# A change to a kernel

A Trainium2 kernel in raw Bass. Each change is traced through the code before it is run; then its result is given, and at the end why.

## The inputs

From the reference program:

~~~python
D_MODEL = 1024
BATCH = 1
SEQ = 512
DEPTH = 2
GRID_W = 64
CTX_LEN = 256
HEAD_DIM = 64
ROPE_THETA = 10000.0
Q_BLOCK = 128
RMS_EPS = 1e-6
H_A = 8
NOPE_A = 64
ROPE_A = 32
V_A = 64
Q_LORA = 384
KV_LORA = 256
H_B = 8
KV_B = 2
G_B = H_B // KV_B
AB_IN = Q_LORA + KV_LORA + ROPE_A + H_B * HEAD_DIM + 2 * KV_B * HEAD_DIM
AB_OUT = H_A * V_A + H_B * HEAD_DIM
H_C = 16
WIN_R = 8
WIN_C = 16
C_WIDTH = H_C * HEAD_DIM
N_GROUPS = 4
EXPERTS_PER_GROUP = 8
N_EXPERTS = N_GROUPS * EXPERTS_PER_GROUP
TOP_K = 2
D_EXPERT = 512
MOE_BLOCK = 128
N_EVEN = (DEPTH + 1) // 2
N_ODD = DEPTH // 2
RET_HEADS = 4
RET_HEAD_DIM = 128
RET_CHUNK = 128
DSA_HEADS = 8
DSA_HEAD_DIM = 64
DSA_PATTERNS = ((128, 1), (512, 4), (2048, 16))
DSA_BLOCK = 128
T5_BUCKETS = 32
T5_MAX_DIST = 2048
MLSTM_HEADS = 4
MLSTM_HEAD_DIM = 256
MLSTM_CHUNK = 128
MLSTM_CONV = 4
D_FF = 2816
FFN_CONV = 3
LN_EPS = 1e-5
DEEPNORM_ALPHA = (2.0 * DEPTH) ** 0.25
DEEPNORM_BETA = (8.0 * DEPTH) ** -0.25
N_ODD_2 = DEPTH // 2
def setup_inputs(seed=0):
    out = dict(first_inputs(seed))
    for name, value in second_inputs(seed + 1).items():
        if name != "x":
            out[name + "_2"] = value
    return out
def setup_inputs(seed=0):
    import zlib
    import numpy as np
    out = dict(_drawn_inputs(seed))
    spreads = {}
    factors = {'norm_mix': 2.919,
     'mla_q_norm': 5.634,
     'mla_kv_norm': 3.095,
     'gqa_q_norm': 6.619,
     'gqa_k_norm': 6.248,
     'na_rpb': 8.0,
     'moe_b_rg': 8.0,
     'moe_b_re': 4.073,
     'rel_bias_2': 6.45,
     'odd_conv_w_2': 5.348,
     'ffn_conv_b_2': 8.0}
    for name, (base, spread) in spreads.items():
        noise = np.random.default_rng([zlib.crc32(name.encode()), seed]).standard_normal(out[name].shape)
        drawn = base * np.exp(spread * noise) if base else spread * noise
        out[name] = __import__('jax').numpy.asarray(drawn.astype(out[name].dtype))
    for name, factor in factors.items():
        out[name] = (out[name] * factor).astype(out[name].dtype)
    return out
~~~

## The kernel

This version passes the check below. Parts that the changes do not touch are left out, as marked.

~~~python
import math
from contextlib import ExitStack
import numpy as np
import concourse.bass as bass
from concourse import mybir
F32 = mybir.dt.float32
F32R = mybir.dt.float32r
I32 = mybir.dt.int32
ACT = mybir.ActivationFunctionType
ALU = mybir.AluOpType
AX = mybir.AxisListType
PART = 128
BANK = 512
D = 1024
DC = D // PART
CTX, SEQ = 256, 512
TOK = CTX + SEQ
CTX_T, SEQ_T, TOK_T = CTX // PART, SEQ // PART, TOK // PART
LAT = slice(CTX, TOK)
DEPTH = 2
# ... lines 21 to 26 left out
H_C, WIN_R, WIN_C = 16, 8, 16
REL_R, REL_C = 2 * WIN_R - 1, 2 * WIN_C - 1
BAND_ROWS = PART
N_GROUPS, PER_GROUP, N_EXPERTS, D_EXPERT = 4, 8, 32, 512
EC = D_EXPERT // PART
SLOTS = 128
# ... lines 33 to 38 left out
FC = D_FF // PART
# ... lines 40 to 64 left out
    return np.repeat(ang.T, 2, axis=0).astype(np.float32)
# ... lines 66 to 121 left out
    def __init__(self, n, src, dst, gain, bias, sums, size, gated=None):
        self.gated = gated
        self.n, self.src, self.dst, self.gain, self.bias, self.sums, self.inv_n = n, src, dst, gain, bias, sums, 1.0 / size
class Load:
    def __init__(self, slot, source, ring, after):
        self.slot, self.source, self.ring, self.after = slot, source, ring, after
class Ready:
    def __init__(self, ahead):
        self.ahead, self.ring, self.after = ahead, None, None
class Product:
    def __init__(self, operands, shape, take, load, engine, finish):
        self.operands, self.shape, self.take, self.load, self.engine, self.finish = operands, shape, take, load, engine, finish
# ... lines 134 to 147 left out
        self.eng, self.sem, self.n = eng, sem, 0
# ... lines 149 to 163 left out
    def sem(name):
        sems.append(nc.alloc_semaphore(f"{tag}_{name}"))
        return sems[-1]
    return sb, ps, sem
def load_stage(nc, A, K, P):
    with ExitStack() as ctx:
        sb, ps, sem = scope(nc, ctx, "load")
# ... lines 171 to 173 left out
        const_in, tokens_in, rows_in = sem("const_in"), sem("tokens_in"), sem("rows_in")
# ... lines 175 to 258 left out
def conditioning_stage(nc, A, P):
    SLABS = 6 * D // BANK
    SLOTS_IN = 4
    TURNS = SLABS // SLOTS_IN
    with ExitStack() as ctx:
        sb, ps, sem = scope(nc, ctx, "ada")
        slab = [sb(f"slab{s}", [PART, DC, BANK]) for s in range(SLOTS_IN)]
        rows = sb("rows", [2, DEPTH, 6 * D])
        acc = [ps(f"acc{s}", [2, BANK]) for s in range(SLOTS_IN)]
# ... lines 268 to 321 left out
def norm_stage(nc, P, tag, jobs, eps, center=False, ahead=None):
    C = max(len(j.src) for j in jobs)
    with ExitStack() as ctx:
        sb, ps, sem = scope(nc, ctx, tag)
# ... lines 326 to 392 left out
def modulate_jobs(P, l, which, spans):
    return [NormJob(
        n=t.stop - t.start,
        src=[P.x[:, c, t] for c in range(DC)],
# ... lines 397 to 407 left out
    def __init__(self, slab, operands, shape, take, engine=None, finish=None):
        self.slab, self.operands, self.shape, self.take, self.engine, self.finish = slab, operands, shape, take, engine, finish
def split_stage(nc, P, tag, x, slabs, products, first, engines=("act", "dve"), banks=8):
    n_x = x.shape[-1]
    with ExitStack() as ctx:
        sb, ps, sem = scope(nc, ctx, tag)
# ... lines 414 to 431 left out
        def result(n):
# ... lines 433 to 499 left out
def product_stage(nc, P, tag, loads, products, engines=("act", "dve"), banks=8, ahead=None):
    with ExitStack() as ctx:
        sb, ps, sem = scope(nc, ctx, tag)
# ... lines 503 to 524 left out
        def result(n):
# ... lines 526 to 557 left out
        if "dve" in engines:
            @block.vector
            def _(dve):
                link = Link(dve, step)
                for n, p in enumerate(products):
                    if engine_of[n] == "dve":
                        dve.wait_ge(ready, n + 1)
                        p.take("dve", result(n), link).then_inc(taken["dve"], 1)
# ... lines 566 to 589 left out
def wide(t):
# ... lines 591 to 593 left out
def rope_stage(nc, P, tag, K, items, spread=None, also=None):
    with ExitStack() as ctx:
        sb, ps, sem = scope(nc, ctx, tag)
# ... lines 597 to 631 left out
        if spread:
            @block.scalar
            def _(act):
                act.wait_ge(rotated, len(items))
                for src, dst in spread:
                    nc.scalar.activation(dst, src, ACT.Copy).then_inc(copied, 1)
# ... lines 638 to 640 left out
        self.before = 0
# ... lines 642 to 650 left out
def attention_stage(nc, P, tag, runs, groups, n_keys, ahead=None):
# ... lines 652 to 662 left out
    with ExitStack() as ctx:
        sb, ps, sem = scope(nc, ctx, tag)
# ... lines 665 to 710 left out
        def _(pe):
            pe.sem_inc(turned_ready, 2)
# ... lines 713 to 725 left out
            def body(run, i, after, j):
# ... lines 727 to 750 left out
                for u in range(U):
# ... lines 752 to 755 left out
                    if waiting is not None:
# ... lines 757 to 767 left out
        def _(act):
            act.sem_inc(turned_taken, 1)
            act.sem_inc(mixed_taken, 2)
            if not biased:
                act.sem_inc(scores_free, 2)
            def exponent(run, i, u):
# ... lines 774 to 779 left out
                src = raised[u % 2] if biased else scores[u % 2]
# ... lines 781 to 783 left out
                if not biased:
                    act.wait_ge(exp_ready, n_tile + 1)
                    act.sem_inc(scores_free, 1)
            def body(run, i, after, j):
                n_turn = i + run.before
                def copy_turned(u):
# ... lines 790 to 793 left out
                    nc.scalar.activation(probs_t[s][g][:, 0:keys // PART, t * PART:(t + 1) * PART],
                                         turned[:, 0:keys].rearrange("p (c q) -> p c q", q=PART), ACT.Copy).then_inc(turned_taken, 1)
                def take(m):
# ... lines 797 to 799 left out
                    nc.scalar.activation(run.out(i, s, groups[g].tiles[0][0], n), mixed[m % 2][s * HEAD:(s + 1) * HEAD, 0:n],
                                         ACT.Copy).then_inc(mixed_taken, 1)
# ... lines 802 to 818 left out
        def _(dve):
            if biased:
                dve.sem_inc(scores_free, 2)
            dve.sem_inc(probs_ready, 2)
            def find_top(run, i, u):
# ... lines 824 to 828 left out
                src = scores[u % 2]
                if biased:
                    dve.wait_ge(probs_ready, n_turn * U + u + 1)
                    src = raised[u % 2]
# ... lines 833 to 843 left out
                    dve.sem_inc(scores_free, 1)
                nc.vector.tensor_reduce(top[:, u % 2:u % 2 + 1], src[:, 0:keys], AX.X, ALU.max, negate=True).then_inc(top_ready, 1)
# ... lines 846 to 861 left out
            for run in runs:
                for s in range(2):
                    if run.halves:
                        nc.vector.memset(run.q[s][run.own(1 - s), :], 0.0).then_inc(cleared, 1)
                    else:
                        dve.sem_inc(cleared, 1)
# ... lines 868 to 961 left out
        P.o = P.h
# ... lines 963 to 989 left out
    split_stage(nc, P, tag, o, slabs, products, first, engines=("dve",))
def extra_blocks(n_tok):
    return (2 * n_tok - 2) // SLOTS
BLOCKS_MAX = N_EXPERTS + extra_blocks(TOK)
def expert_stage(nc, A, K, P, l, first_tok):
    n_tok = TOK - first_tok
    NT = n_tok // PART
    EXTRA = extra_blocks(n_tok)
    BLOCKS = N_EXPERTS + EXTRA
    LOGITS = N_GROUPS + N_EXPERTS
    tag = f"moe{l}"
    with ExitStack() as ctx:
        sb, _, sem = scope(nc, ctx, tag)
        w_gate = [sb(f"w_gate{s}", [PART, DC, D_EXPERT]) for s in range(2)]
        w_up = [sb(f"w_up{s}", [PART, DC, D_EXPERT]) for s in range(2)]
        w_down = [sb(f"w_down{s}", [PART, EC, D]) for s in range(2)]
        slot_token = sb("slot_token", [SLOTS, BLOCKS], I32)
        row_of = sb("row_of", [PART, NT, 2], I32)
        weight = sb("weight", [PART, NT, 2])
        extra_expert = sb("extra_expert", [PART, EXTRA], I32)
        n_extra = sb("n_extra", [PART, 1], I32)
        wide_in = [sem(f"wide_in{s}") for s in range(2)]
        down_in = [sem(f"down_in{s}") for s in range(2)]
        def expert_weights(sp, s, e):
            sp.dma_start(w_gate[s][:], A["moe_w_gate"][l, e].rearrange("a (p c) n -> p (a c) n", c=DC)).then_inc(wide_in[s], 16)
            sp.dma_start(w_up[s][:], A["moe_w_up"][l, e].rearrange("a (p c) n -> p (a c) n", c=DC)).then_inc(wide_in[s], 16)
        def route():
            with ExitStack() as ctx:
# ... lines 1018 to 1029 left out
                before = sb("before", [PART, NT + 1, N_EXPERTS])
# ... lines 1031 to 1056 left out
                def _(sp):
# ... lines 1058 to 1060 left out
                    sp.dma_start(b_route[:, N_GROUPS:], A["moe_b_re"][l:l + 1, :].to_broadcast([PART, N_EXPERTS])).then_inc(consts_in, 16)
                    for name, t in (("earlier", earlier), ("count", count), ("token", token)):
                        sp.dma_start(t[:], K[name]).then_inc(consts_in, 16)
                    for t in range(NT):
                        sp.wait_ge(rows_act, t + 1)
                        sp.wait_ge(rows_dve, t + 1)
                        sp.dma_start(P.h_dram[t * PART:(t + 1) * PART, :], h_rows[:, t % ROWS]).then_inc(rows_out[t % ROWS], 16)
                    for s in range(2):
                        expert_weights(sp, s, bass.ds(s, 1))
                        sp.dma_start(w_down[s][:], rows_of(A["moe_w_down"][l, s])).then_inc(down_in[s], 16)
# ... lines 1071 to 1109 left out
                def _(act):
                    for t in range(NT):
# ... lines 1112 to 1114 left out
                        nc.scalar.activation(h_rows[:, t % ROWS, 0:BANK], turned[t % 2][:, 0:BANK], ACT.Copy).then_inc(rows_act, 1)
# ... lines 1116 to 1120 left out
                def _(dve):
                    for t in range(NT):
# ... lines 1123 to 1125 left out
                        nc.vector.tensor_copy(h_rows[:, t % ROWS, BANK:D], turned[t % 2][:, BANK:D]).then_inc(rows_dve, 1)
# ... lines 1127 to 1148 left out
                    first_largest(open_e[:], N_EXPERTS, 0, chosen[:, 0])
                    link(V.scalar_tensor_tensor(open_e[:], chosen[:, 0], 4 * MASKED, open_e[:], ALU.mult, ALU.add))
                    first_largest(open_e[:], N_EXPERTS, 1, chosen[:, 1])
# ... lines 1152 to 1166 left out
                    link(V.tensor_scalar(extra_of[:], counts, float(SLOTS), None, ALU.is_gt))
                    for j in range(2, (n_tok - 1) // SLOTS + 1):
                        link(V.scalar_tensor_tensor(extra_of[:], counts, float(SLOTS * j), extra_of[:], ALU.is_gt, ALU.add))
                    link(V.tensor_tensor_scan(blocks_after[:], P.ones[:, 0:N_EXPERTS], extra_of[:], 0.0, ALU.mult, ALU.add))
                    link(V.tensor_tensor(blocks_before[:], blocks_after[:], extra_of[:], ALU.subtract))
                    link(V.tensor_copy(n_extra[:], blocks_after[:, N_EXPERTS - 1:N_EXPERTS]))
                    link(V.tensor_tensor(ended[:], count[:, 0:EXTRA].unsqueeze(2).to_broadcast([PART, EXTRA, N_EXPERTS]),
                                         blocks_after[:].unsqueeze(1).to_broadcast([PART, EXTRA, N_EXPERTS]), ALU.is_ge))
                    link(V.tensor_reduce(extra_f[:], ended[:], AX.X, ALU.add))
                    link(V.tensor_scalar(extra_expert[:], extra_f[:], float(N_EXPERTS - 1), None, ALU.min))
                    for j in range(2):
                        link(V.tensor_tensor(work[:], chosen[:, j], ranks[:], ALU.mult))
                        link(V.tensor_reduce(rank[:, j, :], work[:], AX.X, ALU.add))
                        link(V.tensor_scalar(turn[:, j, :], rank[:, j, :], float(SLOTS), None, ALU.is_ge))
                        for m in range(2, (n_tok - 1) // SLOTS + 1):
                            link(V.scalar_tensor_tensor(turn[:, j, :], rank[:, j, :], float(SLOTS * m), turn[:, j, :], ALU.is_ge, ALU.add))
                        link(V.scalar_tensor_tensor(place[:, j, :], turn[:, j, :], -float(SLOTS), rank[:, j, :], ALU.mult, ALU.add))
                        link(V.tensor_tensor(work[:], chosen[:, j], blocks_before[:].unsqueeze(1).to_broadcast([PART, NT, N_EXPERTS]), ALU.mult))
                        link(V.tensor_reduce(block_of[:, j, :], work[:], AX.X, ALU.add))
                        link(V.scalar_tensor_tensor(block_of[:, j, :], block_of[:, j, :], float(N_EXPERTS - 1), turn[:, j, :], ALU.add, ALU.add))
                        link(V.tensor_tensor(block_of[:, j, :], block_of[:, j, :], index[:, j, :], ALU.subtract))
                        link(V.tensor_scalar(more[:, j, :], turn[:, j, :], 0.0, None, ALU.is_gt))
                        link(V.tensor_tensor(more[:, j, :], more[:, j, :], block_of[:, j, :], ALU.mult))
                        link(V.tensor_tensor(block_of[:, j, :], more[:, j, :], index[:, j, :], ALU.add))
                        link(V.scalar_tensor_tensor(row_of[:, :, j], block_of[:, j, :], float(SLOTS), place[:, j, :], ALU.mult, ALU.add))
                        dve.sem_inc(placed, 1)
                        for t in range(NT):
                            V.tensor_scalar(slot_hot[:, j, t, :], count[:, 0:SLOTS], place[:, j, t:t + 1], None, ALU.is_equal).then_inc(hot_ready, 1)
                    dve.wait_ge(slots_ready, 1)
                    V.tensor_copy(slot_token[:], slot_ps).then_inc(slots_taken, 1)
                    dve.wait_ge(slots_taken, 1)
        def blocks_run():
            with ExitStack() as ctx:
                sb, ps, sem = scope(nc, ctx, tag + "b")
                rows_in = [sb(f"rows_in{s}", [SLOTS, D]) for s in range(2)]
                token_now = [sb(f"token_now{s}", [SLOTS, 1], I32) for s in range(2)]
                feats = [sb(f"feats{s}", [PART, DC, SLOTS]) for s in range(2)]
                silu = [sb(f"silu{s}", [PART, EC, SLOTS]) for s in range(2)]
                hidden = [sb(f"hidden{s}", [PART, EC, SLOTS]) for s in range(2)]
                result = [sb(f"result{s}", [SLOTS, D]) for s in range(2)]
                HALF = DC // 2
                turned_lo, turned_hi = (ps(n, [PART, HALF, PART])[:, :, 0:SLOTS] for n in ("turned_lo", "turned_hi"))
                gate_ps = [ps(f"gate_ps{s}", [PART, EC, PART])[:, :, 0:SLOTS] for s in range(2)]
                up_ps = [ps(f"up_ps{s}", [PART, EC, PART])[:, :, 0:SLOTS] for s in range(2)]
                result_ps = ps("result_ps", [SLOTS, D])
                index_ready, index_seen = sem("index_ready"), sem("index_seen")
# ... lines 1213 to 1219 stand in the diff
                    by_chunk = rows_in[s][:].rearrange("t (p c) -> t c p", c=DC)
# ... lines 1221 to 1232 stand in the diff
                        for f in range(EC):
# ... lines 1234 to 1239 stand in the diff
                    def _(sp):
                        with sp.Fori(1, PAIRS) as i:
                            for s in range(2):
                                sp.wait_ge(wide_done, i * 2 + s - 1)
                                expert_weights(sp, s, bass.ds(i * 2 + s, 1))
# ... lines 1245 to 1250 stand in the diff
                            nc.gpsimd.tensor_copy(token_now[s][:], slot_token[:, s:s + 1]).then_inc(index_ready, 1)
                            pool.wait_ge(index_ready, s + 1)
                            nc.gpsimd.indirect_dma_start(rows_in[s][:], None, P.h_dram[0:n_tok, :],
                                                         bass.IndirectOffsetOnAxis(ap=token_now[s][:], axis=0)).then_inc(gathered[s], 16)
                        with pool.Fori(0, PAIRS) as i:
                            for s in range(2):
                                pool.wait_ge(turned_ready, i * 2 + s + 1)
                                nc.gpsimd.tensor_copy(token_now[s][:], slot_token[:, bass.ds(i * 2 + s + 2, 1)]).then_inc(index_ready, 1)
                                pool.wait_ge(index_ready, i * 2 + s + 3)
                                pool.sem_inc(index_seen, 1)
                                nc.gpsimd.indirect_dma_start(rows_in[s][:], None, P.h_dram[0:n_tok, :],
                                                             bass.IndirectOffsetOnAxis(ap=token_now[s][:], axis=0)).then_inc(gathered[s], 16)
                        for s in range(2):
                            pool.wait_ge(gathered[s], PAIRS * 16 + 16)
                    @block.tensor
                    def _(pe):
                        pe.wait_ge(gathered[0], 16)
                        turn_rows(0).then_inc(turned_ready, 1)
                        with pe.Fori(0, PAIRS) as i:
                            for s in range(2):
                                e = i * 2 + s
# ... lines 1272 to 1278 stand in the diff
                                pe.wait_ge(hidden_ready, e + 1)
                                pe.wait_ge(result_act, e + 1)
                                pe.wait_ge(result_dve, e + 1)
                                down_products(s).then_inc(result_ready, 1)
                    @block.scalar
                    def _(act):
                        act.sem_inc(result_act, 1)
                        for s in range(2):
                            act.sem_inc(stored[s], 16)
                        act.wait_ge(turned_ready, 1)
                        nc.scalar.activation(feats[0][:, 0:HALF, :], turned_lo, ACT.Copy).then_inc(feats_act, 1)
# ... lines 1290 to 1296 stand in the diff
                                act.wait_ge(result_ready, e + 1)
                                act.wait_ge(stored[s], i * 16 + 16)
                                nc.scalar.activation(result[s][:, 0:BANK], result_ps[:, 0:BANK], ACT.Copy).then_inc(result_act, 1)
                                act.wait_ge(result_act, e + 2)
                                act.wait_ge(result_dve, e + 2)
                                act.dma_start(P.y_dram[bass.ds(e * SLOTS, SLOTS), :], result[s][:]).then_inc(stored[s], 16)
                        for s in range(2):
                            act.wait_ge(stored[s], PAIRS * 16 + 16)
                    @block.vector
                    def _(dve):
                        dve.sem_inc(result_dve, 1)
                        dve.wait_ge(turned_ready, 1)
                        nc.vector.tensor_copy(feats[0][:, HALF:DC, :], turned_hi).then_inc(feats_dve, 1)
                        with dve.Fori(0, PAIRS) as i:
# ... lines 1311 to 1316 stand in the diff
                                dve.wait_ge(result_ready, e + 1)
                                dve.wait_ge(stored[s], i * 16 + 16)
# ... lines 1319 to 1390 stand in the diff
                picked = [[sb(f"picked{n}{j}", [PART, D]) for j in range(2)] for n in range(2)]
                mixed = [sb(f"mixed{n}", [PART, D]) for n in range(2)]
                row_now = sb("row_now", [PART, NT, 2, 1], I32)
                turned = [ps(f"turned{n}", [PART, DC, PART]) for n in range(2)]
                picked_in = [P.pool_sems[l][3 + n] for n in range(2)]
                halved, mixed_ready, turned_ready, added = sem("halved"), sem("mixed_ready"), sem("turned_ready"), sem("added")
                block = ctx.enter_context(nc.Block())
                @block.gpsimd
                def _(pool):
                    for t in range(NT):
                        if t >= 2:
                            pool.wait_ge(mixed_ready, t - 1)
                        for j in range(2):
                            nc.gpsimd.indirect_dma_start(picked[t % 2][j][:], None, P.y_dram[0:BLOCKS * SLOTS, :],
                                                         bass.IndirectOffsetOnAxis(ap=row_of[:, t, j:j + 1], axis=0)).then_inc(picked_in[t % 2], 16)
                @block.tensor
                def _(pe):
                    for t in range(NT):
                        pe.wait_ge(mixed_ready, t + 1)
                        if t >= 2:
                            pe.wait_ge(added, (t - 1) * DC)
                        for c in range(DC):
                            last = nc.tensor.transpose(turned[t % 2][:, c, :], mixed[t % 2][:, c * PART:(c + 1) * PART], P.ident[:])
                        last.then_inc(turned_ready, 1)
                @block.vector
                def _(dve):
                    def mix(t):
                        dve.wait_ge(picked_in[t % 2], 32 * (t // 2 + 1))
                        if t >= 2:
                            dve.wait_ge(turned_ready, t - 1)
# ... lines 1421 to 1436 left out
        probe(nc, f"route{l}", [slot_token[:], row_of[:], weight[:], extra_expert[:], n_extra[:]])
        blocks_run()
        combine()
def clear_rows(P, sp):
    cols = P.zero.shape[-1]
    zero = P.zero[0:SLOTS].unsqueeze(1).to_broadcast([SLOTS, D // cols, cols])
    for b in range(N_EXPERTS, BLOCKS_MAX):
        sp.dma_start(P.y_dram[b * SLOTS:(b + 1) * SLOTS, :].rearrange("p (a b) -> p a b", b=cols), zero).then_inc(P.rows_cleared, 16)
CLEARED = 16 * (BLOCKS_MAX - N_EXPERTS)
# ... lines 1446 to 1450 left out
        sb, ps, sem = scope(nc, ctx, tag)
# ... lines 1452 to 1479 left out
def neighbourhood_mixer(nc, A, K, P, q, first, ahead):
    with ExitStack() as ctx:
# ... lines 1482 to 1485 left out
        for n in range(3 * D // HALF_SLAB):
            part, at = divmod(n, D // HALF_SLAB)
# ... lines 1488 to 1492 left out
            elif part == 1:
                feature_slab(nc, products, n, lambda j, at=at: k[:, 2 * at + j, :], wide(TOK))
# ... lines 1495 to 1526 left out
        HALF = H_C // 2
        for part in range(2):
            with ExitStack() as low:
                sb, _, _ = scope(nc, low, f"win{part}")
                table = sb("table", [PART, GRID_W, HALF, REL_R - 1])
                window_tables(nc, A, K, P, f"tab{part}", rpb_cols, slice(part * HALF, (part + 1) * HALF), table)
                pair0 = part * HALF // 2
                def source(i, s):
                    return (q[s * HEAD:(s + 1) * HEAD, bass.ds(i + pair0, 1), :],
                            v[:, :, bass.ds((i + pair0) * 2 * HEAD + s * HEAD, HEAD)])
                def keys(i, s):
                    return k[:, bass.ds(i + pair0, 1), :]
                def out(i, s, q0, n):
                    return q[s * HEAD:(s + 1) * HEAD, bass.ds(i + pair0, 1), q0:q0 + n]
                def bias(i, s, t):
                    j0 = REL_R // 2 - 1 - 2 * t
                    rows = table[:, :, bass.ds(i * 2 + s, 1), j0:j0 + ROWS].rearrange("p c a r -> p (a r) c")
                    return [(0, CTX, None), (CTX, SEQ, rows)]
                attention_stage(nc, P, f"attn_n{part}", [HeadPairs(PART, True, HALF // 2, source, keys, out, bias)], groups, TOK,
# ... lines 1546 to 1557 left out
def retention_stage(nc, K, P, q, k, v, y):
    with ExitStack() as ctx:
        sb, ps, sem = scope(nc, ctx, "ret")
# ... lines 1561 to 1563 left out
        acc = [ps(f"acc{n}", [PART, BANK]) for n in range(2)]
# ... lines 1565 to 1601 left out
        def _(act):
            for h in range(RET_H):
                act.wait_ge(acc_ready, (h + 1) * SEQ_T)
                nc.scalar.activation(y[:, h, :], acc[h % 2][:], ACT.Copy).then_inc(taken, 1)
def distance_tables(nc, A, K, P, table):
    SPAN = SEQ + PART
    with ExitStack() as ctx:
        sb, ps, sem = scope(nc, ctx, "dist")
# ... lines 1610 to 1612 left out
        acc = [ps(f"acc{n}", [PART, 2, BANK]) for n in range(2)]
# ... lines 1614 to 1642 left out
        def _(dve):
# ... lines 1644 to 1646 left out
            for h in range(DSA_H):
# ... lines 1648 to 1650 left out
                nc.vector.tensor_copy(rows[h % 2][:], acc[h % 2][:].rearrange("p b n -> p (b n)")[:, 0:SPAN]).then_inc(rows_ready, 1)
# ... lines 1652 to 1707 left out
        sb, ps, sem = scope(nc, ctx, "gates")
# ... lines 1709 to 1767 left out
def memory_stage(nc, K, P, q, k, v, gate_o, key_log, minus_top, floor, ahead):
    DCH = ML_D // PART
    with ExitStack() as ctx:
        sb, ps, sem = scope(nc, ctx, "mem")
# ... lines 1772 to 1778 left out
        acc = [[ps(f"acc{n}{e}", [PART, BANK]) for e in range(DCH + 1)] for n in range(2)]
        future_in, masked_ready, decay_ready, scores_ready = sem("future_in"), sem("masked_ready"), sem("decay_ready"), sem("scores_ready")
        weighted_ready, acc_ready, step, done = sem("weighted_ready"), sem("acc_ready"), sem("step"), sem("done")
# ... lines 1782 to 1788 left out
        def _(pe):
# ... lines 1790 to 1798 left out
            for n in range(N):
# ... lines 1800 to 1803 left out
                if h >= 2 and b == 0:
                    pe.wait_ge(done, (h - 1) * DCH)
# ... lines 1806 to 1822 left out
        def _(dve):
# ... lines 1824 to 1832 left out
            for n in range(N):
# ... lines 1834 to 1842 left out
                if b == SEQ_T - 1:
# ... lines 1844 to 1847 left out
                    for e in range(DCH):
                        link(V.tensor_tensor(part[e][:], acc[h % 2][e][:], size[:], ALU.mult))
                        V.tensor_tensor(P.o[:, h * DCH + e, LAT], part[e][:], gate_o[:, h * DCH + e, :], ALU.mult).then_inc(done, 1)
# ... lines 1851 to 1887 left out
def ffn_stage(nc, A, P, l, first):
# ... lines 1889 to 1891 left out
    with ExitStack() as ctx:
        sb, _, sem = scope(nc, ctx, tag)
        hidden = sb("hidden", [PART, FC, SEQ])
# ... lines 1895 to 1898 left out
        w_down = A["ffn_w_down_2"][l]
        with ExitStack() as up:
# ... lines 1901 to 1905 left out
            gate_ps = [ps(f"gate_ps{s}", [PART, BANK]) for s in range(2)]
            up_ps = [ps(f"up_ps{s}", [PART, BANK]) for s in range(2)]
            slab_in = [sem(f"slab_in{s}") for s in range(2)]
            acc_ready, conv_step, silu_ready, hidden_ready = sem("acc_ready"), sem("conv_step"), sem("silu_ready"), sem("hidden_ready")
# ... lines 1910 to 1913 left out
            def _(sp):
                first.wait(sp)
                for s in range(2):
                    sp.sem_inc(slab_in[s], 32)
# ... lines 1918 to 1922 left out
                for n, at in enumerate((0, (FC - 1) * PART)):
                    sp.dma_start(ends[:, n, :], w_down[at:at + PART, :]).then_inc(ends_in, 16)
                for s in range(RING):
                    sp.dma_start(down[s][:], w_down[(1 + s) * PART:(2 + s) * PART, :]).then_inc(down_in[s], 16)
            @block.tensor
            def _(pe):
                for c in range(DC):
                    pe.wait_ge(x_split, c + 1)
                with pe.Fori(0, PAIRS) as i:
                    for s in range(2):
                        pe.wait_ge(w_split, i * 2 + s + 1)
                        pe.wait_ge(hidden_ready, i * 2 + s + 1)
# ... lines 1935 to 1940 left out
            def _(dve):
                V = nc.vector
                dve.sem_inc(hidden_ready, 2)
# ... lines 1944 to 1949 left out
                def process(s, i):
# ... lines 1951 to 1954 left out
                    V.tensor_scalar(mixed[s][:], gate_ps[s][:], col(taps + (FFN_CONV - 1) * FC), col(shift), ALU.mult, ALU.add).then_inc(conv_step, 1)
# ... lines 1956 to 1959 left out
                    dve.wait_ge(silu_ready, j + 1)
                    V.tensor_tensor(hidden[:, bass.ds(j, 1), :], mixed[s][:].unsqueeze(1), up_ps[s][:].unsqueeze(1), ALU.mult).then_inc(hidden_ready, 1)
# ... lines 1962 to 1976 left out
            def _(act):
                with act.Fori(0, PAIRS) as i:
                    for s in range(2):
                        act.wait_ge(conv_step, i * 2 * FFN_CONV + (s + 1) * FFN_CONV)
                        nc.scalar.activation(mixed[s][:], mixed[s][:], ACT.Silu).then_inc(silu_ready, 1)
        with ExitStack() as last:
            sb, ps, sem = scope(nc, last, tag + "d")
            TURNS = (FC - 2) // RING
            acc = [ps(f"acc{c}", [PART, BANK]) for c in range(DC)]
# ... lines 1986 to 1990 left out
            def _(sp):
                with sp.Fori(1, TURNS) as i:
                    for s in range(RING):
                        sp.wait_ge(split_done, (i * RING + s + 2 - RING) * 2)
                        sp.dma_start(down[s][:], w_down[bass.ds((i * RING + s + 1) * PART, PART), :]).then_inc(down_in[s], 16)
            @block.tensor
            def _(pe):
                pe.sem_inc(acc_step, 2)
# ... lines 1999 to 2012 left out
            def _(dve):
                V = nc.vector
                def split(slot, j, weights, rows):
                    dve.wait_ge(acc_step, j + 1)
                    V.tensor_copy(w_hi[slot][:], weights).then_inc(rounded, 1)
                    V.tensor_copy(h_hi[slot][:].unsqueeze(1), rows).then_inc(rounded, 1)
                    dve.wait_ge(rounded, j * 2 + 2)
                    V.tensor_tensor(w_lo[slot][:], weights, w_hi[slot][:].bitcast(F32), ALU.subtract).then_inc(split_done, 1)
# ... lines 2021 to 2030 left out
                for c in range(DC):
                    x = P.x[:, c, LAT]
                    V.scalar_tensor_tensor(x, x, ALPHA, acc[c][:], ALU.mult, ALU.add).then_inc(taken, 1)
def store_stage(nc, P, out):
    with ExitStack() as ctx:
        sb, ps, sem = scope(nc, ctx, "store")
# ... lines 2037 to 2039 left out
        stored = [sem(f"stored{n}") for n in range(2)]
# ... lines 2041 to 2083 left out
        sem = ctx.enter_context(nc.semaphore("dbg"))
# ... lines 2085 to 2092 left out
def build(nc, A, K, out):
    with ExitStack() as ctx:
        sb, _, _ = scope(nc, ctx, "all")
        P = Place(col=param_columns())
        P.x = sb("x", [PART, DC, TOK])
        P.h = sb("h", [PART, DC, TOK])
        P.cols = sb("cols", [PART, len(PARAM_BLOCKS) * PART])
        P.cond = sb("cond", [PART, DC, 2])
        P.mod = sb("mod", [PART, DEPTH, 6 * DC, 2])
        P.scale = sb("scale", [PART, DEPTH, 2, DC, 2])
        P.gq_gain = sb("gq_gain", [PART, 1])
        P.eps = sb("eps", [PART, 2])
        P.ident, P.ones, P.half_ones = (sb(n, [PART, PART]) for n in ("ident", "ones", "half_ones"))
        P.ahead = sb("ahead", [PART, DC, BANK])
        P.ahead_in, P.ahead_loads = nc.alloc_semaphore("ahead_in"), 0
        P.zero, P.rows_cleared = sb("zero", [PART, 128]), nc.alloc_semaphore("rows_cleared")
        P.h_dram = nc.dram_tensor("h_rows", [TOK, D], F32, kind="Internal").ap()
        P.t_dram = nc.dram_tensor("t_rows", [DSA_H, PART * (SEQ + PART)], F32, kind="Internal").ap()
        P.y_dram = nc.dram_tensor("y_rows", [BLOCKS_MAX * SLOTS, D], F32, kind="Internal").ap()
        P.pool_sems = [[nc.alloc_semaphore(f"pool{l}_{n}") for n in range(5)] for l in range(DEPTH)]
# ... lines 2113 to 2169 left out
def kernel(**inputs):
# ... lines 2171 to 2173 left out
    arrays, A, K = {}, {}, {}
# ... lines 2175 to 2181 left out
    result = run_bass_kernel_spmd(nc, [arrays], core_ids=[0])
    return result.results[0]["out"]
~~~

## The check

Each version is built for the chip and then run in the instruction-level simulator with its race detector on. The run must end, and the outputs must be finite and agree with the reference within bounds. A version can fail by a data race, a semaphore race, a deadlock, NaN or inf, wrong values, a read of memory that it has not written, or a refusal by the build. The simulator fills memory that was never written with NaN and refuses most reads of bytes that still belong to an earlier tile.

## Change 1, to the kernel above

~~~diff
--- before.py
+++ after.py
@@ -1213,7 +1213,9 @@
                 gathered = [P.pool_sems[l][s] for s in range(2)]
                 stored = [sem(f"stored{s}") for s in range(2)]
                 turned_ready, feats_act, feats_dve = sem("turned_ready"), sem("feats_act"), sem("feats_dve")
-                wide_done, silu_ready, hidden_ready, result_ready = sem("wide_done"), sem("silu_ready"), sem("hidden_ready"), sem("result_ready")
+                gate_done, wide_done = sem("gate_done"), sem("wide_done")
+                silu_ready, hidden_ready, result_ready = sem("silu_ready"), sem("hidden_ready"), sem("result_ready")
+                x_weights = sem("x_weights")
                 result_act, result_dve = sem("result_act"), sem("result_dve")
                 PAIRS = N_EXPERTS // 2
                 def turn_rows(s):
@@ -1221,12 +1223,11 @@
                     for c in range(DC):
                         last = nc.tensor.transpose((turned_lo, turned_hi)[c // HALF][:, c % HALF, :], by_chunk[:, c, :], P.ident[0:SLOTS, 0:SLOTS])
                     return last
-                def wide_products(s):
-                    for acc, w in ((gate_ps, w_gate), (up_ps, w_up)):
-                        for f in range(EC):
-                            for c in range(DC):
-                                last = nc.tensor.matmul(acc[s][:, f, :], w[s][:, c, f * PART:(f + 1) * PART], feats[s][:, c, :],
-                                                        start=c == 0, stop=c == DC - 1)
+                def wide_products(acc, w, s):
+                    for f in range(EC):
+                        for c in range(DC):
+                            last = nc.tensor.matmul(acc[s][:, f, :], w[s][:, c, f * PART:(f + 1) * PART], feats[s][:, c, :],
+                                                    start=c == 0, stop=c == DC - 1)
                     return last
                 def down_products(s):
                     for half in range(2):
@@ -1234,6 +1235,11 @@
                             last = nc.tensor.matmul(result_ps[:, half * BANK:(half + 1) * BANK], hidden[s][:, f, :],
                                                     w_down[s][:, f, half * BANK:(half + 1) * BANK], start=f == 0, stop=f == EC - 1)
                     return last
+                def extra_weights(sp, i):
+                    e = nc.sync.value_load(extra_expert[0:1, bass.ds(i, 1)], min_val=0, max_val=N_EXPERTS - 1)
+                    for w, src in ((w_gate, "moe_w_gate"), (w_up, "moe_w_up")):
+                        sp.dma_start(w[0][:], A[src][l, bass.ds(e, 1)].rearrange("a (p c) n -> p (a c) n", c=DC)).then_inc(x_weights, 16)
+                    sp.dma_start(w_down[0][:], A["moe_w_down"][l, bass.ds(e, 1)].rearrange("a (c p) n -> p (a c) n", p=PART)).then_inc(x_weights, 16)
                 with ExitStack() as main:
                     block = main.enter_context(nc.Block())
                     @block.sync
@@ -1245,6 +1251,10 @@
                                 sp.wait_ge(result_ready, i * 2 + s - 1)
                                 sp.dma_start(w_down[s][:], A["moe_w_down"][l, bass.ds(i * 2 + s, 1)].rearrange(
                                     "a (c p) n -> p (a c) n", p=PART)).then_inc(down_in[s], 16)
+                        n = nc.sync.value_load(n_extra[0:1, 0:1], min_val=0, max_val=EXTRA)
+                        with sp.If(n > 0):
+                            sp.wait_ge(result_ready, N_EXPERTS - 1)
+                            extra_weights(sp, 0)
                     @block.gpsimd
                     def _(pool):
                         for s in range(2):
@@ -1272,7 +1282,8 @@
                                 pe.wait_ge(feats_act, e + 1)
                                 pe.wait_ge(feats_dve, e + 1)
                                 pe.wait_ge(wide_in[s], i * 32 + 32)
-                                wide_products(s).then_inc(wide_done, 1)
+                                wide_products(gate_ps, w_gate, s).then_inc(gate_done, 1)
+                                wide_products(up_ps, w_up, s).then_inc(wide_done, 1)
                                 pe.wait_ge(gathered[1 - s], i * 16 + 16 * (s + 1))
                                 turn_rows(1 - s).then_inc(turned_ready, 1)
                                 pe.wait_ge(down_in[s], i * 16 + 16)
@@ -1290,7 +1301,7 @@
                         with act.Fori(0, PAIRS) as i:
                             for s in range(2):
                                 e = i * 2 + s
-                                act.wait_ge(wide_done, e + 1)
+                                act.wait_ge(gate_done, e + 1)
                                 nc.scalar.activation(silu[s][:], gate_ps[s], ACT.Silu).then_inc(silu_ready, 1)
                                 act.wait_ge(turned_ready, e + 2)
                                 nc.scalar.activation(feats[1 - s][:, 0:HALF, :], turned_lo, ACT.Copy).then_inc(feats_act, 1)
@@ -1311,6 +1322,7 @@
                             for s in range(2):
                                 e = i * 2 + s
                                 dve.wait_ge(silu_ready, e + 1)
+                                dve.wait_ge(wide_done, e + 1)
                                 nc.vector.tensor_tensor(hidden[s][:], silu[s][:], up_ps[s], ALU.mult).then_inc(hidden_ready, 1)
                                 dve.wait_ge(turned_ready, e + 2)
                                 nc.vector.tensor_copy(feats[1 - s][:, HALF:DC, :], turned_hi).then_inc(feats_dve, 1)
@@ -1319,72 +1331,82 @@
                                 nc.vector.tensor_copy(result[s][:, BANK:D], result_ps[:, BANK:D]).then_inc(result_dve, 1)
                 with ExitStack() as extra:
                     sb, ps, sem = scope(nc, extra, tag + "x")
-                    x_weights, x_stored, x_done = sem("weights"), sem("stored"), sem("done")
-                    x_gathered = P.pool_sems[l][2]
+                    x_stored, x_gathered = sem("stored"), P.pool_sems[l][2]
                     x_index, x_turned, x_act, x_dve = sem("index"), sem("turned"), sem("act"), sem("dve")
-                    x_wide, x_silu, x_hidden, x_result = sem("wide"), sem("silu"), sem("hidden"), sem("result")
+                    x_gate, x_wide, x_silu, x_hidden, x_result = sem("gate"), sem("wide"), sem("silu"), sem("hidden"), sem("result")
+                    x_result_act, x_result_dve = sem("result_act"), sem("result_dve")
                     block = extra.enter_context(nc.Block())
+                    def each_block(eng, engine, further, finish):
+                        n = engine.value_load(n_extra[0:1, 0:1], min_val=0, max_val=EXTRA)
+                        with eng.If(n > 0):
+                            if finish is not None:
+                                finish(0)
+                        with eng.If(n > 1):
+                            with eng.Fori(1, EXTRA) as i:
+                                with eng.If(n > i):
+                                    further(i)
+                                    if finish is not None:
+                                        finish(i)
                     @block.sync
                     def _(sp):
-                        n = nc.sync.value_load(n_extra[0:1, 0:1], min_val=0, max_val=EXTRA)
-                        with sp.Fori(0, EXTRA) as i:
-                            with sp.If(n > i):
-                                e = nc.sync.value_load(extra_expert[0:1, bass.ds(i, 1)], min_val=0, max_val=N_EXPERTS - 1)
-                                for w, src, form in ((w_gate, "moe_w_gate", "a (p c) n -> p (a c) n"), (w_up, "moe_w_up", "a (p c) n -> p (a c) n")):
-                                    sp.dma_start(w[0][:], A[src][l, bass.ds(e, 1)].rearrange(form, c=DC)).then_inc(x_weights, 16)
-                                sp.dma_start(w_down[0][:], A["moe_w_down"][l, bass.ds(e, 1)].rearrange("a (c p) n -> p (a c) n", p=PART)).then_inc(x_weights, 16)
-                                sp.wait_ge(x_act, i * 2 + 2)
-                                sp.wait_ge(x_dve, i * 2 + 2)
-                                sp.dma_start(P.y_dram[bass.ds((i + N_EXPERTS) * SLOTS, SLOTS), :], result[0][:]).then_inc(x_stored, 16)
-                                sp.wait_ge(x_stored, i * 16 + 16)
-                                sp.sem_inc(x_done, 1)
+                        def further(i):
+                            sp.wait_ge(x_result, i)
+                            extra_weights(sp, i)
+                        each_block(sp, nc.sync, further, None)
                     @block.gpsimd
                     def _(pool):
-                        pool.sem_inc(x_done, 1)
-                        n = nc.gpsimd.value_load(n_extra[0:1, 0:1], min_val=0, max_val=EXTRA)
-                        with pool.Fori(0, EXTRA) as i:
-                            with pool.If(n > i):
-                                pool.wait_ge(x_done, i + 1)
-                                nc.gpsimd.tensor_copy(token_now[0][:], slot_token[:, bass.ds(i + N_EXPERTS, 1)]).then_inc(x_index, 1)
-                                pool.wait_ge(x_index, i + 1)
-                                pool.sem_inc(index_seen, 1)
-                                nc.gpsimd.indirect_dma_start(rows_in[0][:], None, P.h_dram[0:n_tok, :],
-                                                             bass.IndirectOffsetOnAxis(ap=token_now[0][:], axis=0)).then_inc(x_gathered, 16)
+                        def further(i):
+                            pool.wait_ge(x_turned, i - 1)
+                            nc.gpsimd.tensor_copy(token_now[0][:], slot_token[:, bass.ds(i + N_EXPERTS, 1)]).then_inc(x_index, 1)
+                            pool.wait_ge(x_index, i)
+                            pool.sem_inc(index_seen, 1)
+                            nc.gpsimd.indirect_dma_start(rows_in[0][:], None, P.h_dram[0:n_tok, :],
+                                                         bass.IndirectOffsetOnAxis(ap=token_now[0][:], axis=0)).then_inc(x_gathered, 16)
+                        each_block(pool, nc.gpsimd, further, None)
                     @block.tensor
                     def _(pe):
-                        n = nc.tensor.value_load(n_extra[0:1, 0:1], min_val=0, max_val=EXTRA)
-                        with pe.Fori(0, EXTRA) as i:
-                            with pe.If(n > i):
-                                pe.wait_ge(x_gathered, i * 16 + 16)
-                                turn_rows(0).then_inc(x_turned, 1)
-                                pe.wait_ge(x_weights, i * 48 + 48)
-                                pe.wait_ge(x_act, i * 2 + 1)
-                                pe.wait_ge(x_dve, i * 2 + 1)
-                                wide_products(0).then_inc(x_wide, 1)
-                                pe.wait_ge(x_hidden, i + 1)
-                                down_products(0).then_inc(x_result, 1)
+                        def further(i):
+                            pe.wait_ge(x_gathered, i * 16)
+                            turn_rows(0).then_inc(x_turned, 1)
+                            pe.wait_ge(x_act, i)
+                            pe.wait_ge(x_dve, i)
+                            pe.wait_ge(x_result_act, i)
+                            pe.wait_ge(x_result_dve, i)
+                        def finish(i):
+                            pe.wait_ge(x_weights, i * 48 + 48)
+                            wide_products(gate_ps, w_gate, 0).then_inc(x_gate, 1)
+                            wide_products(up_ps, w_up, 0).then_inc(x_wide, 1)
+                            pe.wait_ge(x_hidden, i + 1)
+                            down_products(0).then_inc(x_result, 1)
+                        each_block(pe, nc.tensor, further, finish)
                     @block.scalar
                     def _(act):
-                        n = nc.scalar.value_load(n_extra[0:1, 0:1], min_val=0, max_val=EXTRA)
-                        with act.Fori(0, EXTRA) as i:
-                            with act.If(n > i):
-                                act.wait_ge(x_turned, i + 1)
-                                nc.scalar.activation(feats[0][:, 0:HALF, :], turned_lo, ACT.Copy).then_inc(x_act, 1)
-                                act.wait_ge(x_wide, i + 1)
-                                nc.scalar.activation(silu[0][:], gate_ps[0], ACT.Silu).then_inc(x_silu, 1)
-                                act.wait_ge(x_result, i + 1)
-                                nc.scalar.activation(result[0][:, 0:BANK], result_ps[:, 0:BANK], ACT.Copy).then_inc(x_act, 1)
+                        def further(i):
+                            act.wait_ge(x_turned, i)
+                            nc.scalar.activation(feats[0][:, 0:HALF, :], turned_lo, ACT.Copy).then_inc(x_act, 1)
+                            act.wait_ge(x_stored, i * 16)
+                        def finish(i):
+                            act.wait_ge(x_gate, i + 1)
+                            nc.scalar.activation(silu[0][:], gate_ps[0], ACT.Silu).then_inc(x_silu, 1)
+                            act.wait_ge(x_result, i + 1)
+                            nc.scalar.activation(result[0][:, 0:BANK], result_ps[:, 0:BANK], ACT.Copy).then_inc(x_result_act, 1)
+                            act.wait_ge(x_result_act, i + 1)
+                            act.wait_ge(x_result_dve, i + 1)
+                            act.dma_start(P.y_dram[bass.ds((i + N_EXPERTS) * SLOTS, SLOTS), :], result[0][:]).then_inc(x_stored, 16)
+                        each_block(act, nc.scalar, further, finish)
                     @block.vector
                     def _(dve):
-                        n = nc.vector.value_load(n_extra[0:1, 0:1], min_val=0, max_val=EXTRA)
-                        with dve.Fori(0, EXTRA) as i:
-                            with dve.If(n > i):
-                                dve.wait_ge(x_turned, i + 1)
-                                nc.vector.tensor_copy(feats[0][:, HALF:DC, :], turned_hi).then_inc(x_dve, 1)
-                                dve.wait_ge(x_silu, i + 1)
-                                nc.vector.tensor_tensor(hidden[0][:], silu[0][:], up_ps[0], ALU.mult).then_inc(x_hidden, 1)
-                                dve.wait_ge(x_result, i + 1)
-                                nc.vector.tensor_copy(result[0][:, BANK:D], result_ps[:, BANK:D]).then_inc(x_dve, 1)
+                        def further(i):
+                            dve.wait_ge(x_turned, i)
+                            nc.vector.tensor_copy(feats[0][:, HALF:DC, :], turned_hi).then_inc(x_dve, 1)
+                            dve.wait_ge(x_stored, i * 16)
+                        def finish(i):
+                            dve.wait_ge(x_silu, i + 1)
+                            dve.wait_ge(x_wide, i + 1)
+                            nc.vector.tensor_tensor(hidden[0][:], silu[0][:], up_ps[0], ALU.mult).then_inc(x_hidden, 1)
+                            dve.wait_ge(x_result, i + 1)
+                            nc.vector.tensor_copy(result[0][:, BANK:D], result_ps[:, BANK:D]).then_inc(x_result_dve, 1)
+                        each_block(dve, nc.vector, further, finish)
         def combine():
             with ExitStack() as ctx:
                 sb, ps, sem = scope(nc, ctx, tag + "c")
~~~

### Trace

1. Hunks in order.
   - Semaphores: `gate_done` and `x_weights` are added in the `blocks_run` scope.
   - `wide_products` now takes one accumulator and one weight at a time.
   - `extra_weights` is new. It loads `w_gate[0]`, `w_up[0]` and `w_down[0]`, each with `x_weights` +16.
   - Main sync: it issues the weights of extra block 0 under `n > 0`.
   - Main tensor: `gate_done` follows the gate half, `wide_done` the up half.
   - Main scalar waits on `gate_done`; main vector gains a `wide_done` wait.
   - Extra part: `x_done` is removed, and `x_gate`, `x_result_act` and `x_result_dve` are added. Block 0 is peeled, the loop runs from 1, and the store moves from sync to scalar.

2. Banks for the split products. `gate_ps[s]` and `up_ps[s]` are [128, 4, 128] fp32, 2048 bytes each, so each is one bank. With `turned_lo`, `turned_hi` and `result_ps` (two banks) the total is 1+1+2+2+2 = 8. Scalar reads `gate_ps[0]` while tensor writes `up_ps[0]`, which is another bank, so there is no collision. The Trainium skill's PSUM page makes the hazard per bank and quadrant.

3. Main loop, e=0: tensor brings `gate_done` to 1, then `wide_done` to 1. Scalar writes `silu[0]`. Vector waits `silu_ready` 1 and `wide_done` 1 before it reads both operands.
   At e=2, is `gate_ps[0]` still being read? Tensor passed `hidden_ready` 1 at e=0, and vector increments that after `silu_ready` 1, so the read is over.
   At e=31 the same chain holds with 32. `feats[1-s]` is still written after `turned_ready` e+2, which tensor issues after both halves of e.

4. Can scalar overwrite `silu[s]` early at e=2? Its previous trips waited `result_ready` 1, and that needs `hidden_ready` 1, after vector's read. Closed.

5. Early weights: do they overwrite slot 0 in use? The last slot 0 expert is e=30. `sp.wait_ge(result_ready, N_EXPERTS - 1)` waits for 31, which is the down product of e=30. Tensor matmuls complete in order, so the reads of all three slot 0 tensors are over. Their earlier loads were awaited through `wide_in[0]` and `down_in[0]`. Expert 31 reads slot 1.
   The three DMAs may cross the end of the main block, but `x_weights` lives in the outer scope and tensor waits for 48. `n_extra` and `extra_expert` come from `route()`, whose block has ended.

6. Where does block 32 get its features, with gather and turn peeled off? At i=15, s=0 the pool loop copies column 15*2+0+2 = 32 and gathers it into `rows_in[0]`. At e=31 tensor waits `gathered[0]` for 15*16+32 = 272, turns slot 0, and scalar and vector copy to `feats[0]`. So `finish(0)` has the right input. The pool's final wait is also 16*16+16 = 272.

7. Extra trip i=1. Pool: `x_turned` >= 0, column 33, `x_index` >= 1, gather to 16. Overwriting `rows_in[0]` and `token_now[0]` is safe, since the main block ended after the turn and the gather.
   Tensor waits 16, turns (`x_turned` 1), then waits `x_act` 1, `x_dve` 1, `x_result_act` 1 and `x_result_dve` 1, and `x_weights` 96.
   Sync waits `x_result` 1 before overwriting the weights. Scalar writes `feats[0]` after `x_turned` 1, which is behind block 0's products on tensor.

8. Trip i=2: pool waits `x_turned` 1. That turn followed the wait on `x_gathered` 16, so rows and index are free. `turned_lo` is free through `x_act` 1. A last trip i=10 (EXTRA is 11 for 768 tokens) would wait `x_turned` 9, `x_gathered` 160 and `x_weights` 528. The sums match the increments.

9. `result[0]` inside the loop: both writers wait `x_stored` for i*16 in `further(i)`, and scalar waits `x_result_act` and `x_result_dve` for i+1 before the store. All right for every store but the last.

10. Who waits for the last store? The old sync code had `sp.wait_ge(x_stored, i * 16 + 16)` in every trip. Now `finish(i)` ends with `act.dma_start(... result[0][:]).then_inc(x_stored, 16)`. The only waits are `act.wait_ge(x_stored, i * 16)` and vector's copy, both for earlier stores.
    With n=1: the store of block 32 is issued, `n > 1` is false, and scalar leaves the block with `x_stored` anywhere from 0 to 16. With n=3: stores 0 and 1 are awaited in `further(1)` and `further(2)`, and the third is not. No line follows `each_block(act, ...)`. The main block's scalar code does end with waits on both `stored[s]`.

11. Could the end of the block cover it? It orders the instruction streams. The DMA page of the Trainium skill says that only the full completion count shows that data has landed, roughly 2 µs after issue. The new weight loads themselves count on a DMA outliving a block. So nothing printed orders this store with what follows.

12. What meets it? First the `extra` scope closes. `x_stored = sem("stored")` comes from the scope's helper, which gathers its semaphores in `sems`. The exit code is left out, but such a list serves release and clearing at exit. A clear of `x_stored` then has an unordered +16 still to come.
    After that `blocks_run` gives back `result[0]` while the store may still be reading it, and `combine()` gathers from `P.y_dram[0:BLOCKS * SLOTS, :]` with no wait on the store: a DRAM race, possibly stale rows.

13. Is the path taken? It needs one expert with more than 128 assignments. Layer 0 has 768*2 = 1536 assignments over 32 experts, 48 on average. `moe_b_rg` is scaled by 8 and `moe_b_re` by 4.073, which may skew the routing somewhat; n > 0 is likely.

14. Operands: scalar may issue a DMA and does so in the main block; `value_load` on sync existed before. The new names differ in tag and cause no clash visible here.

15. Weighing: the main loop and the extra handshakes hold, and the fault is the missing final wait on `x_stored`. It is met first at scope exit, as a clear against a pending increment, and next as a data race on `y_dram` or `result[0]`. The forecast is a semaphore race, with a data race as second choice; a pass would need routing without extra blocks or a hidden wait on `x_stored`.

Verdict before the run: it fails with a semaphore race (chance of passing: 10 in 100).

### Result

The version failed with a semaphore race.

~~~text
SemaphoreRace: Pool (I-5525) clears semaphore 239:moe0x_stored from 16 to 0 but is not ordered after these increments of it, which may then land after it:
  Activation (I-5419) (incremented it to 16)
~~~

## Trying a fix

Steps 10 and 12 found this: Activation I-5419 is the scalar-issued result store, and Pool I-5525 clears `moe0x_stored` at scope exit with its completion unawaited. The repair must await all `n` stores, including the last; placed after the conditional trips, it lets earlier stores keep their deferred waits.

~~~diff
--- before.py
+++ after.py
@@ -1348,4 +1348,5 @@
                                     if finish is not None:
                                         finish(i)
+                        return n
                     @block.sync
                     def _(sp):
@@ -1394,5 +1395,6 @@
                             act.wait_ge(x_result_dve, i + 1)
                             act.dma_start(P.y_dram[bass.ds((i + N_EXPERTS) * SLOTS, SLOTS), :], result[0][:]).then_inc(x_stored, 16)
-                        each_block(act, nc.scalar, further, finish)
+                        n = each_block(act, nc.scalar, further, finish)
+                        act.wait_ge(x_stored, n * 16)
                     @block.vector
                     def _(dve):
~~~

Each of the `n` taken trips issues one store worth 16, so `n * 16` is the exact total, and zero trips wait for nothing. Scalar then leaves the block after every store has landed, which orders the clear, the reuse of `result[0]` and the gather in `combine()`. The risk is the build's handling of a loaded value in a wait after the branches, or a race that this one hid. Both seem modest, since `n` already stays live across the loop. Chance of passing: 82 in 100.

The patched version passed the check.

The run confirms that one wait for `n * 16` on scalar, after the branches, clears the reported race, and that the build takes a loaded value there; the patched version was not run on a chip. It cures the fault: every store has landed before scalar leaves the block. Stores before the last keep the deferred waits of `further(i)`, so no part of the change is given up. The printed lines show no second place to mend.

## Why change 1 failed

A clear must be ordered after every earlier increment of its semaphore, which may otherwise land after it, as the message puts it. The Trainium skill's DMA page adds that only the full completion count shows landed data. Before the change, `sp.wait_ge(x_stored, i * 16 + 16)` in every taken trip protected these lines, the last trip included.

On a chip (not run) harm follows too: `combine()` gathers from `P.y_dram` without waiting for this store, so it can read stale rows, and a late increment can follow the clear.

The trace in hindsight. Steps 9 and 10 decided it: every store but the last is awaited, shown for one block and for three.

The recounts hold: EXTRA is 1534 // 128 = 11; at i=10 the waits are 9, 160 and 528; the gather wait at e=31 is 272; the PSUM banks sum to 8; 1536 / 32 is 48.

Step 12 inferred the clear at scope exit from the name `sems`, with the exit code left out; the message confirms it, and names Pool. Step 13 guessed that extra blocks occur; the value 16 confirms it, and fits exactly one in layer 0. The unordered gather from `y_dram` was not reported; the patched version does not have it, since its wait for `n * 16` covers every store.

To carry over. When a store loop is rewritten so that trip i waits for the store of trip i-1, check who waits for the last store, above all when only one trip runs, before its semaphore is cleared and its DRAM rows are gathered.
